# A change to a kernel

A Trainium2 kernel in raw Bass. Each change is traced through the code before it is run; then its result is given, and at the end why.

## The inputs

From the reference program:

~~~python
D_MODEL = 1024
BATCH = 1
SEQ = 128
DEPTH = 2
DEC_BATCH = 1
DEC_SEQ = 128
PAST_LEN = 128
GRID_W = 64
MIX_WIDTH = D_MODEL
HEAD_DIM = 64
ATT_WIDTH = MIX_WIDTH // 2
N_ATT_HEADS = ATT_WIDTH // HEAD_DIM
N_KV_HEADS = N_ATT_HEADS // 4
ML_WIDTH = MIX_WIDTH - ATT_WIDTH
N_ML_HEADS = 4
ML_HEAD_DIM = ML_WIDTH // N_ML_HEADS
MLSTM_CHUNK = 64
Q_BLOCK = 128
ROPE_BASE = 10000.0
N_EXPERTS = 16
N_EXPERT_GROUPS = 4
EXPERTS_PER_GROUP = N_EXPERTS // N_EXPERT_GROUPS
TOP_K = 2
D_EXPERT = 512
EPS = 1e-6
IN_WIDTHS = (ATT_WIDTH, N_KV_HEADS * HEAD_DIM, N_KV_HEADS * HEAD_DIM,
             ML_WIDTH, ML_WIDTH, ML_WIDTH, ML_WIDTH, 2 * N_ML_HEADS, 2 * N_ML_HEADS)
D_IN = sum(IN_WIDTHS)
kernel_name = 'hybrid_mlstm_gqa_grouped_moe_diffusion_step'
_drawn_inputs = setup_inputs
def setup_inputs(seed: int = 0) -> dict:
    key = jax.random.key(seed)
    ks = jax.random.split(key, 26)
    nrm = lambda k, shape, s=1.0: jax.random.normal(k, shape, jnp.float32) * s
    L = DEPTH
    return {
        'x_prompt': nrm(ks[0], (BATCH, SEQ, D_MODEL)),
        'x_sample': nrm(ks[1], (DEC_BATCH, DEC_SEQ, D_MODEL)),
        'c': nrm(ks[2], (DEC_BATCH, D_MODEL)),
        'cache_k': nrm(ks[3], (DEC_BATCH, L, PAST_LEN, N_KV_HEADS, HEAD_DIM)),
        'cache_v': nrm(ks[4], (DEC_BATCH, L, PAST_LEN, N_KV_HEADS, HEAD_DIM)),
        'state_C': nrm(ks[5], (DEC_BATCH, L, 2, N_ML_HEADS, ML_HEAD_DIM, ML_HEAD_DIM), 0.3),
        'state_n': nrm(ks[6], (DEC_BATCH, L, 2, N_ML_HEADS, ML_HEAD_DIM), 0.3),
        'state_m': nrm(ks[7], (DEC_BATCH, L, 2, N_ML_HEADS), 0.5),
        'c_ctx': nrm(ks[8], (D_MODEL,)),
        'w_mod': nrm(ks[9], (L, D_MODEL, 6 * D_MODEL), 0.5 * D_MODEL ** -0.5),
        'b_mod': nrm(ks[10], (L, 6 * D_MODEL), 0.02),
        'g_mix': 1.0 + nrm(ks[11], (L, D_MODEL), 0.1),
        'g_ffn': 1.0 + nrm(ks[12], (L, D_MODEL), 0.1),
        'w_in': nrm(ks[13], (L, D_MODEL, D_IN), D_MODEL ** -0.5),
        'b_igate': nrm(ks[14], (L, 2, N_ML_HEADS), 0.1),
        'b_fgate': jnp.linspace(3.0, 6.0, N_ML_HEADS, dtype=jnp.float32) + nrm(ks[15], (L, 2, N_ML_HEADS), 0.1),
        'g_q': 1.0 + nrm(ks[16], (L, HEAD_DIM), 0.1),
        'g_k': 1.0 + nrm(ks[17], (L, HEAD_DIM), 0.1),
        'g_mh': 1.0 + nrm(ks[18], (L, ML_WIDTH), 0.1),
        'w_out': nrm(ks[19], (L, MIX_WIDTH, D_MODEL), MIX_WIDTH ** -0.5),
        'w_router': nrm(ks[20], (D_MODEL, N_EXPERTS), D_MODEL ** -0.5),
        'b_router': nrm(ks[21], (N_EXPERTS,), 0.01),
        'w_e_gate': nrm(ks[22], (L, N_EXPERTS, D_MODEL, D_EXPERT), D_MODEL ** -0.5),
        'w_e_up': nrm(ks[23], (L, N_EXPERTS, D_MODEL, D_EXPERT), D_MODEL ** -0.5),
        'w_e_down': nrm(ks[24], (L, N_EXPERTS, D_EXPERT, D_MODEL), D_EXPERT ** -0.5),
    }
def setup_inputs(seed=0):
    import zlib
    import numpy as np
    out = dict(_drawn_inputs(seed))
    spreads = {}
    factors = {'g_q': 5.595, 'state_m': 2.681}
    for name, (base, spread) in spreads.items():
        noise = np.random.default_rng([zlib.crc32(name.encode()), seed]).standard_normal(out[name].shape)
        drawn = base * np.exp(spread * noise) if base else spread * noise
        out[name] = __import__('jax').numpy.asarray(drawn.astype(out[name].dtype))
    for name, factor in factors.items():
        out[name] = (out[name] * factor).astype(out[name].dtype)
    return out
~~~

## The kernel

This version passes the check below. Parts that the changes do not touch are left out, as marked.

~~~python
from contextlib import ExitStack
import numpy as np
import concourse.bass as bass
from concourse import mybir
F32 = mybir.dt.float32
I32 = mybir.dt.int32
BF16 = mybir.dt.bfloat16
ALU = mybir.AluOpType
ACT = mybir.ActivationFunctionType
AX_X = mybir.AxisListType.X
P = 128
D = 1024
KD = D // P
DEPTH = 2
NB = 2
TOK = NB * P
GRID_W = 64
HD = 64
NQ = 8
NKV = 2
MH = 4
# ... lines 22 to 34 left out
GATE0 = 2816
NG = 16
RING = 6
WB = 512
SECTIONS = 3
SEC = MOD // SECTIONS
SEC_SLOTS = 4
SEC_ROWS = KD // SEC_SLOTS
SEC_C = SEC // P
ROWS_L = MODC + KD + KD + MH + 8
A_GMIX, A_GFFN, A_GMH, A_N0 = MODC, MODC + KD, MODC + 2 * KD, MODC + 2 * KD + MH
# ... lines 46 to 52 stand in the diff
    t = np.arange(P)
    out = np.zeros((P, C_END), np.float32)
# ... lines 55 to 64 left out
    out[:, C_IOTA:C_IOTA + TOK] = np.arange(TOK)[None, :]
    out[:, C_TIE:C_TIE + 16] = (np.arange(4)[None, :] < np.arange(4)[:, None]).reshape(1, 16)
    for q in range(4):
        for e in range(NG):
            i, d, h = e // 8, e // 4 % 2, e % 4
# ... lines 70 to 77 stand in the diff
    plan = {}
    def put(key, bank, signalled=True):
        plan[key] = (bank, uses[bank], fulls[bank])
        uses[bank] += 1
        fulls[bank] += signalled
    for l in range(DEPTH):
        put(("rows", l), 6)
    for r in range(4):
        put(("x", r), r)
    put(("modrow", 0, 0), 7)
    put(("modcol", 0, 0), 7)
    for l in range(DEPTH):
        rot = [0]
# ... lines 91 to 96 stand in the diff
            for b in range(NB):
                turn((g, b))
# ... lines 99 to 106 stand in the diff
            turn(("ST", b))
        at = [0]
        def att(key):
            put((key, l), 4 + at[0] % 3)
# ... lines 111 to 124 left out
        for sec in later_sections(l):
# ... lines 126 to 142 left out
        for bank, n in enumerate((2 * (PAIRS - 1), PAIRS, 2 * PAIRS, 2 * PAIRS)):
            uses[bank] += n
            fulls[bank] += n
        for i in range(4):
            put((("y", i), l), 4 + i)
    for r in range(4):
        put(("out", r), r)
# ... lines 150 to 152 left out
def weight_plan():
# ... lines 154 to 156 left out
    def put(key):
        nonlocal n
        plan[key] = (n % RING, n // RING, last[n % RING])
        last[n % RING] = key
        n += 1
# ... lines 162 to 175 stand in the diff
            put(("expert", l, i))
        n += RING * (PAIRS - 1)
    return plan
def build(nc, t):
    banks, weights = bank_plan(), weight_plan()
    with ExitStack() as ctx:
        def sem(name):
            return ctx.enter_context(nc.semaphore(name))
        def sb(name, shape, dt=F32, where=ctx):
            return where.enter_context(nc.sbuf_tensor(name, shape, dt))
        ps = [ctx.enter_context(nc.psum_tensor(f"ps{i}", [P, 512], F32)) for i in range(8)]
        ring = sb("ring", [P, RING, KD * WB])
        cst = sb("cst", [P, C_END])
        ones = sb("ones", [P, P])
        eps = sb("eps", [P, 1])
        xT = sb("xT", [P, KD, TOK])
        hT = sb("hT", [P, KD, TOK])
        cT = sb("cT", [P, KD * NB + 30])
# ... lines 194 to 196 left out
        wg = sb("wg", [P, DEPTH * KD * NG + 16])
        wr = sb("wr", [P, KD, E])
        gbc = sb("gbc", [64, DEPTH, 2])
        gqk = sb("gqk", [P, DEPTH, 2, HD])
# ... lines 201 to 219 left out
        ident = cst[:, C_ID:C_ID + P]
        keep = cst[:, C_KEEP:C_KEEP + 2 * P].rearrange("p (d t) -> p d t", d=2)
        before = cst[:, C_BEFORE:C_BEFORE + P]
# ... lines 223 to 244 left out
        scans = prob[0:64, 8 * P:18 * P].rearrange("p (b q t) -> p b q t", b=NB, q=5)
        gl = prob[:, 18 * P:20 * P]
        on = qkr[:, :, 0:NQ * HD]
        inter_s = pT1.ap().rearrange("p i j k t -> p (i j k t)")[:, 0:4 * (MD + 1)].rearrange("p (n d e) -> p n d e", n=2, d=2)
        with ExitStack() as experts:
# ... lines 250 to 266 left out
            sscat = sb("sscat", [SLOTS, TOK], where=experts)
# ... lines 268 to 271 left out
        rowsin = prob[0:ROWS_L, 0:DEPTH * P].rearrange("p (l c) -> p l c", l=DEPTH)
        condr = prob[:, 1024:1024 + NB * KD].rearrange("p (b k) -> p b k", b=NB)
        conde = prob[:, 1280:1280 + NB * KD].rearrange("p (b k) -> p b k", b=NB)
        bank_full = [sem(f"bank_full{i}") for i in range(8)]
        bank_read = [sem(f"bank_read{i}") for i in range(8)]
        slot_landed = [sem(f"slot_landed{i}") for i in range(RING)]
        mod_read = sem("mod_read")
# ... lines 279 to 284 stand in the diff
                 "head_rstd ml_ready head_sum part_ready c0_ready logit_max logit_exp mask_ready pick_ready gates_ready "
                 "gpick_ready silu_exp silu_step").split()
        (ones_set, cond_exp, cond_silu, mod_ready, square_a, xr_ready, h_a, h_v, awr_ready, sdot_ready, log1p, scan_diff, scan_exp,
         decay_exp, decay_ready, qk_sq, qk_ssq, qk_rstd, qk_ready, score_max, kw_ready, head_ssq,
         head_rstd, ml_ready, head_sum, part_ready, c0_ready, logit_max, logit_exp, mask_ready, pick_ready, gates_ready,
         gpick_ready, silu_exp, silu_step) = (sem(n) for n in names)
        (spill_turn, spill_landed, spill_pick, spill_gathered, spill_in, spill_hidden, spill_exp, spill_silu,
         spill_act, spill_down, spill_back) = (
            [sem(f"{n}{l}") for l in range(DEPTH)] for n in (
                "spill_turn", "spill_landed", "spill_pick", "spill_gathered", "spill_in", "spill_hidden", "spill_exp",
                "spill_silu", "spill_act", "spill_down", "spill_back"))
        y_out, kv_out, m0_clear, eps_set = sem("y_out"), sem("kv_out"), sem("m0_clear"), sem("eps_set")
        def full(eng, key):
            bank, _, n = banks[key]
            eng.wait_ge(bank_full[bank], n + 1)
            return ps[bank]
# ... lines 301 to 333 left out
        def _(sp):
            w_mod = t["w_mod"].rearrange("l (p k) n -> l p k n", p=P)
            w_in = t["w_in"].rearrange("l (k p) n -> l p k n", p=P)
# ... lines 337 to 340 left out
            def expert_read(l, i, p):
                base = banks["moe_full", l]
                if i in (0, 1):
                    sp.wait_ge(bank_full[1], p + (base[1] + 1))
                elif i in (2, 3):
                    sp.wait_ge(bank_full[2], 2 * p + (base[2] + 1))
                else:
                    sp.wait_ge(bank_full[2], 2 * p + (base[2] + 2))
            def was_read(key):
                if key[0] == "mod":
                    _, ml, ms, i = key
                    if i < SEC_SLOTS - 1:
                        sp.wait_ge(mod_read, (SEC_SLOTS - 1) * (SECTIONS * ml + ms) + i + 1)
                    else:
                        full(sp, ("modcol", ml, ms))
                elif key[0] == "out":
                    full(sp, (("mix", 2 * key[2] + 1), key[1]))
                elif key[0] == "expert":
# ... lines 359 to 366 stand in the diff
                if last is not None:
                    was_read(last)
                elif slot == RING - 1:
                    taken(sp, ("x", 0), ("x", 1), ("x", 2), ("x", 3))
                dst = ring[:, slot, 0:KD * width].rearrange("p (k n) -> p k n", k=k)
# ... lines 372 to 389 stand in the diff
                    for i, (w, j, k) in enumerate(blocks):
                        slot, _, last = weights["expert", l, i]
# ... lines 392 to 395 left out
                        sp.dma_start(ring[:, slot, :].rearrange("p (k n) -> p k n", k=k),
                                     w[l, 2 * p + j]).then_inc(slot_landed[slot], 16)
                pair_loads(0)
                with sp.Fori(1, PAIRS) as p:
                    pair_loads(p)
                with sp.If(largest(sp, l) > SLOTS):
                    for i in SPILL_BLOCKS:
                        expert_read(l, i, PAIRS - 1)
                    with sp.Fori(0, E) as e:
                        sp.wait_ge(spill_turn[l], SPILLS * e + 1)
# ... lines 406 to 408 left out
                    sp.wait_ge(spill_turn[l], SPILLS * E + 1)
            for b, name in enumerate(("y_prompt", "y_sample")):
                for half in range(2):
                    taken(sp, ("out", 2 * b + half))
                sp.dma_start(t[name][0], otok[:, b, :]).then_inc(y_out, 16)
            sp.wait_ge(y_out, 16 * NB)
        @block.tensor
        def _(pe):
            def begin(key):
                bank, n, _ = banks[key]
                if n > 0:
                    pe.wait_ge(bank_read[bank], n)
                return ps[bank]
            def done(key, ins):
                ins.then_inc(bank_full[banks[key][0]], 1)
            def landed(key, p=0):
                slot, n, _ = weights[key]
                pe.wait_ge(slot_landed[slot], p * 16 + 16 * (n + 1))
                return ring[:, slot, :]
            def section_rows(l, s, *which):
                if 0 in which:
                    begin(("modrow", l, s))
                for i in which:
                    w = landed(("mod", l, s, i)).rearrange("p (k n) -> p k n", k=SEC_ROWS)
# ... lines 433 to 439 stand in the diff
                    else:
                        done(("modrow", l, s), mm)
            def section_columns(l, s):
                taken(pe, ("modrow", l, s))
                bank = begin(("modcol", l, s))
                for j in range(4):
                    mm = pe.transpose(bank[:, j * P:(j + 1) * P], mod_row(l, s)[:, j * P:(j + 1) * P], ident)
                done(("modcol", l, s), mm)
            def norm_sums(key, square, n, ks, first, last):
                if first:
                    begin(key)
                bank = ps[banks[key][0]]
                pe.wait_ge(square_a, 4 * n + ks[-1] // 2 + 1)
                for k in ks:
                    mm = pe.matmul(bank[:, 0:TOK], ones[:, :], square[:, k, :], start=first and k == ks[0],
# ... lines 455 to 457 left out
            def raw_logits(l, i):
# ... lines 459 to 463 left out
                for k in (2 * i, 2 * i + 1):
                    for b in range(NB):
                        q, c = 32 * (k % 4), (NB * k + b) * E
                        mm = pe.matmul(ps[4 + b][q:q + 32, 0:P], awr[:, c:c + 32], xT[:, k, b * P:(b + 1) * P],
                                       start=(k < 4), stop=(k >= 4))
                        if i == 3 and k == KD - 1:
                            done((("logits", b), l), mm)
            pe.wait_ge(const_in, 16)
            pe.wait_ge(ones_set, 3)
            pe.wait_ge(rows_in, 16 * ROW_LOADS * DEPTH)
            for l in range(DEPTH):
                bank = begin(("rows", l))
                done(("rows", l), pe.transpose(bank[:, 0:ROWS_L], rowsin[:, l, :], ident[0:ROWS_L, 0:ROWS_L]))
            pe.wait_ge(x_in, 16 * NB)
            for r in range(4):
                b, half = r // 2, r % 2
                bank = begin(("x", r))
                for k in range(4):
                    c = (4 * half + k) * P
# ... lines 483 to 490 stand in the diff
                    section_columns(0, 0)
                def project(g, which=range(NB), fresh=False):
                    _, width = PROJ[g]
                    w = landed((g, l))[:, 0:KD * width].rearrange("p (k n) -> p k n", k=KD)
                    for b in which:
                        bank = begin(((g, b), l))
# ... lines 497 to 502 left out
                        done(((g, b), l), mm)
                def project_turned(g, which):
                    w = landed((g, l)).rearrange("p (k n) -> p k n", k=KD)
                    for i in which:
                        bank = begin(((g, i), l))
                        for j in range(2):
                            h = 2 * i + j
                            for k in range(KD):
                                mm = pe.matmul(bank[:, j * TOK:(j + 1) * TOK], w[:, k, h * MD:(h + 1) * MD], hT[:, k, :],
# ... lines 512 to 518 stand in the diff
                    for k in range(KD):
                        q, c = 32 * (k % 4), (l * KD + k) * NG
                        mm = pe.matmul(bank[q:q + 32, 0:TOK], wg[:, c:c + 32], hT[:, k, :], start=(k < 4), stop=(k >= 4))
                    done(("gates", l), mm)
                def gate_rows():
                    bank = begin(("gateT", l))
                    taken(pe, ("gates", l))
                    for i in range(2):
                        c = C_SELG + 64 * i
                        mm = pe.matmul(bank[0:64, i * TOK:(i + 1) * TOK], cst[:, c:c + 64], gl, start=True, stop=True)
                    done(("gateT", l), mm)
                def scan_columns():
                    bank = begin(("scanT", l))
                    pe.wait_ge(scan_exp, l + 1)
                    for b in range(NB):
                        for q in range(4):
# ... lines 535 to 550 stand in the diff
                project_turned("mq", (1,))
# ... lines 552 to 560 stand in the diff
                    taken(pe, (("mk", b), l))
# ... lines 562 to 568 stand in the diff
                    for h in range(MH):
# ... lines 570 to 576 stand in the diff
                    pe.wait_ge(qk_ready, NB * l + b + 1)
                    for j in range(4):
                        mm = pe.transpose(bank[:, j * P:(j + 1) * P], qkr[:, b, j * P:(j + 1) * P], ident)
                    done((f"qT{b}", l), mm)
                    bank = begin((f"kT{b}", l))
                    for g in range(NKV):
# ... lines 583 to 585 left out
                        for i, src in enumerate(blocks):
                            at = (g * len(blocks) + i) * P
                            for half in range(2):
# ... lines 589 to 595 stand in the diff
                    par, g = i % 2, i // 2
                    for j in range(2):
# ... lines 598 to 604 stand in the diff
                    bank = begin((f"s0{par}", l))
                    for j in range(4):
# ... lines 607 to 613 stand in the diff
                    for n in range(4):
                        c = i * 512 + n * P
                        mm = pe.transpose(bank[:, n * P:(n + 1) * P], prob[:, c:c + P], ident)
                    done((f"p1{i}", l), mm)
                for par in range(2):
                    bank = begin((f"p0{par}", l))
                    taken(pe, (f"s0{par}", l))
                    for j in range(4):
                        c = (4 + par) * 512 + j * P
                        mm = pe.transpose(bank[:, j * P:(j + 1) * P], prob[:, c:c + P], ident)
                    done((f"p0{par}", l), mm)
                taken(pe, (("akv", 0), l), (("akv", 1), l))
                for g in range(NKV):
                    bank = begin((f"o1{g}", l))
# ... lines 628 to 648 left out
                def carried(h):
# ... lines 650 to 653 left out
                    done((("inter", h), l), mm)
                def turn_heads(b):
                    bank = begin((f"oT{b}", l))
                    taken(pe, (f"o{b}0", l), (f"o{b}1", l))
                    for j in range(4):
                        mm = pe.transpose(bank[:, j * P:(j + 1) * P], on[:, b, j * P:(j + 1) * P], ident)
                    done((f"oT{b}", l), mm)
# ... lines 661 to 665 left out
                for h in range(MH):
                    carried(h)
                    own(1, h)
# ... lines 669 to 675 stand in the diff
                    for d in range(2):
# ... lines 677 to 683 stand in the diff
                bank = begin(("shiftdot", l))
                for k in range(KD):
                    mm = pe.matmul(bank[0:NB, 0:E], modc[:, l % 2, 3 * KD + k, :], wr[:, k, :], start=(k == 0), stop=(k == KD - 1))
                done(("shiftdot", l), mm)
                for b in range(NB):
                    bank = begin((("mlT", b), l))
                    pe.wait_ge(ml_ready, NB * l + b + 1)
                    for h in range(MH):
                        mm = pe.transpose(bank[:, h * P:(h + 1) * P], og[:, b, h * MD:(h + 1) * MD], ident)
                    done((("mlT", b), l), mm)
                taken(pe, ("oT1", l), ("oT0", l))
                filler = l + 1 < DEPTH
                for i in range(4):
                    w = landed(("out", l, i // 2)).rearrange("p (k n) -> p k n", k=KD)
                    bank = begin((("mix", i), l))
# ... lines 699 to 755 left out
                def gather(p, half):
# ... lines 757 to 766 left out
                    mm.then_inc(bank_full[0 if bank is ps[0] else 3], 1)
# ... lines 768 to 892 left out
        def _(act):
# ... lines 894 to 908 left out
            def section_row(l, s):
                key = ("modrow", l, s)
                bank = full(act, key)
                act.activation(mod_row(l, s), bank[:, :], ACT.Copy).then_inc(free(key), 1)
# ... lines 913 to 925 left out
            def modulate(l, which, square, b, ks):
                for k in ks:
                    act.activation(hT[:, k, b * P:(b + 1) * P], square[:, k, b * P:(b + 1) * P], ACT.Identity,
                                   scale=amp[:, l % 2, which, k, b:b + 1],
                                   bias=modc[:, l % 2, 3 * KD * which + k, b:b + 1]).then_inc(h_a, 1)
            for l in range(DEPTH):
                if l > 0:
                    act.wait_ge(state_out, 16 * STATE_OUTS * l)
                squares(0, lambda i: [("x", r) for r in range(4)] if l == 0 else [(("y", i), l - 1)], sq)
                rms(l, 0)
                if l == 0:
                    section_row(0, 0)
# ... lines 938 to 942 left out
                    modulate(l, 0, sq, b, (2, 4, 6))
                for b in range(NB):
# ... lines 945 to 954 stand in the diff
                                    bias=gbc[:, l, 0:1]))
                act.activation(rows[:, 1, :, :].rearrange("p b t -> p (b t)"), bank[0:64, TOK:2 * TOK], ACT.Identity,
                               bias=gbc[:, l, 1:2]).then_inc(free(key), 1)
# ... lines 958 to 963 left out
                for b in range(NB):
                    ins = act.activation(scans[:, b, 2:5, :], scans[:, b, 2:5, :], ACT.Exp)
# ... lines 966 to 993 left out
                def exponent(i):
# ... lines 995 to 997 left out
                    for j, n in enumerate(heads_of(i)):
# ... lines 999 to 1002 left out
                    ins.then_inc(free(key), 1)
# ... lines 1004 to 1010 stand in the diff
                spread(("p12", l), pT1[:, 2, :, :, :].rearrange("p j k t -> p (j k t)"))
# ... lines 1012 to 1051 left out
                act.wait_ge(state_out, 16 * STATE_OUTS * (l + 1))
# ... lines 1053 to 1085 left out
                def pair(p, first=False, last=False):
                    act.wait_ge(bank_full[1], p + (base[1] + 1))
                    act.activation(ex[:, :], ps[1][:, :], ACT.Exp, scale=-1.0).then_inc(silu_exp, 1)
# ... lines 1089 to 1094 left out
                    act.activation(hidT[:, :, :].rearrange("p k c -> p (k c)"), ps[3][:, :], ACT.Copy).then_inc(bank_read[3], 1)
# ... lines 1096 to 1098 left out
                    act.activation(ye[:, 0:512], ps[3][:, :], ACT.Copy).then_inc(bank_read[3], 1)
# ... lines 1100 to 1114 left out
        def _(dve):
# ... lines 1116 to 1122 left out
            dve.memset(wg[:, DEPTH * KD * NG:], 0.0).then_inc(ones_set, 1)
# ... lines 1124 to 1128 left out
            dve.tensor_tensor(cT[:, 0:NB * KD].rearrange("p (k b) -> p b k", b=NB), condr, conde, ALU.mult).then_inc(cond_silu, 1)
# ... lines 1130 to 1133 left out
            def modulation_columns(l, s):
                key = ("modcol", l, s)
                bank = full(dve, key)
                c = SEC_C * s
                dve.tensor_tensor(modc[:, l % 2, c:c + SEC_C, :].rearrange("p (g j) b -> p g j b", g=4),
                                  bank[:, :].rearrange("p (j g r) -> p g j r", j=4, g=4)[:, :, :, 0:NB],
                                  per_col(cols[:, l, c:c + SEC_C].rearrange("p (g j) -> p g j", g=4), NB),
                                  ALU.add).then_inc(free(key), 1)
                taken(dve, key)
                if s != 1:
                    which, scale, g = (0, KD, A_GMIX) if s == 0 else (1, 4 * KD, A_GFFN)
                    dve.scalar_tensor_tensor(amp[:, l % 2, which, :, :], modc[:, l % 2, scale:scale + KD, :], 1.0,
                                             per_col(cols[:, l, g:g + KD], NB), ALU.add, ALU.mult).then_inc(mod_ready, 1)
# ... lines 1147 to 1167 left out
            def residual(l, name, gate, which=range(4)):
                for i in which:
                    key = ((name, i), l)
                    bank = full(dve, key)
                    for j in range(2):
                        for b in range(NB):
                            x = xT[:, 2 * i + j, b * P:(b + 1) * P]
                            c = j * TOK + b * P
                            ins = dve.scalar_tensor_tensor(x, bank[:, c:c + P], modc[:, l % 2, gate * KD + 2 * i + j, b:b + 1],
                                                           x, ALU.mult, ALU.add)
# ... lines 1178 to 1183 stand in the diff
                    step(dve.tensor_scalar(gqk[:, :, 0, :], gqk[:, :, 0, :], HD ** -0.5, None, ALU.mult))
                dve.wait_ge(log1p, l + 1)
                step(dve.scalar_tensor_tensor(rows[:, 1, :, :], rows[:, 1, :, :], 0.0, rows[:, 2, :, :], ALU.min, ALU.subtract))
                for b in range(NB):
                    for d in range(2):
                        q, way = slice(32 * d, 32 * d + 32), slice(None, None, 1 - 2 * d)
# ... lines 1190 to 1192 left out
                step(dve.tensor_tensor(scans[:, :, 1, :], rows[:, 0, :, :], rows[:, 3, :, :], ALU.subtract))
                for b in range(NB):
                    for d in range(2):
                        q, way = slice(32 * d, 32 * d + 32), slice(None, None, 1 - 2 * d)
                        note(dve.tensor_tensor_scan(scans[q, b, 0, way], scans[q, b, 1, way], scans[q, b, 1, way],
                                                         m0[q, l, b:b + 1], ALU.max, ALU.max))
                settle()
                for b in range(NB):
                    dve.tensor_scalar(scans[:, b, 2, :], scans[:, b, 0, :], -1.0, m0[:, l, b:b + 1], ALU.mult, ALU.add)
# ... lines 1202 to 1249 left out
                for b in range(NB):
                    heads = qkr[:, b, :].rearrange("p (h d) -> p h d", d=HD)
                    dve.tensor_tensor(heads[:, 0:NQ, :], heads[:, 0:NQ, :], repeat(gqk[:, l, 0, :], NQ), ALU.mult)
                    ins = dve.tensor_tensor(heads[:, NQ:, :], heads[:, NQ:, :], repeat(gqk[:, l, 1, :], NKV), ALU.mult)
# ... lines 1254 to 1260 left out
                for half in range(2):
                    pieces = [a.rearrange("p h (r s i) -> p h r s i", r=2, s=2) for a in (turned, heads)]
                    sin = cst[:, C_SIN:C_SIN + HD].rearrange("p (r s i) -> p r s i", r=2, s=2)
                    ins = dve.tensor_tensor(pieces[0][:, :, :, half, :], pieces[1][:, :, :, 1 - half, :],
# ... lines 1265 to 1273 left out
                for b in range(NB):
                    key = (("ST", b), l)
                    bank = full(dve, key)
                    for d in range(2):
                        ins = dve.tensor_tensor(W[:, d, :, b, :], bank[:, :].rearrange("p (h t) -> p h t", h=MH),
# ... lines 1279 to 1281 left out
                dve.wait_ge(layer_in, 16 * LAYER_LOADS * (l + 1))
# ... lines 1283 to 1288 left out
                for i in range(6):
                    key = (f"s1{i}", l) if i < 4 else (f"s0{i - 4}", l)
                    bank = full(dve, key)
# ... lines 1292 to 1298 stand in the diff
                    bank = full(dve, key)
                    dve.tensor_copy(dst, bank[:, :]).then_inc(free(key), 1)
# ... lines 1301 to 1354 left out
                dve.wait_ge(state_out, 16 * STATE_OUTS * (l + 1))
# ... lines 1356 to 1362 left out
                dve.tensor_tensor(awr[:, 0:KD * NB * E].rearrange("p (k b e) -> p k b e", k=KD, b=NB),
                                  per_col(amp[:, l % 2, 1, :, :], E),
                                  wr[:, :, :].unsqueeze(2).broadcast_to([P, KD, NB, E]), ALU.mult).then_inc(awr_ready, 1)
# ... lines 1366 to 1435 left out
                def pair(p, first=False):
# ... lines 1437 to 1442 left out
                    dve.tensor_tensor(ex[:, :], ps[1][:, :], ex[:, :], ALU.mult).then_inc(silu_step, 1)
# ... lines 1444 to 1455 left out
                    dve.tensor_copy(ye[:, 512:1024], ps[2][:, :]).then_inc(bank_read[2], 1)
# ... lines 1457 to 1459 left out
                def spill(e, c):
                    n = SPILLS * e + c + 1
                    dve.wait_ge(spill_turn[l], n)
                    for b in range(NB):
                        one = rt[:, R_POS, bass.ds(e + b * E, 1)].broadcast_to([P, SLOTS])
                        ins = dve.tensor_tensor(spick[:, b, :], cst[:, bass.ds(c * SLOTS + (C_IOTA + SLOTS), SLOTS)], one,
# ... lines 1466 to 1469 left out
                    for b in range(NB):
                        one = rt[:, R_G, bass.ds(e + b * E, 1)].broadcast_to([P, SLOTS])
                        ins = dve.tensor_tensor(sgate[:, b, :], spick[:, b, :], one, ALU.mult)
                    ins.then_inc(spill_pick[l], 1)
                    dve.wait_ge(spill_gathered[l], n)
                    dve.tensor_copy(xe[:, 0:4, :].rearrange("p k c -> p (k c)"), ps[0][:, :]).then_inc(spill_silu[l], 1)
                    dve.tensor_copy(sscat[:, :], ps[1][0:SLOTS, 0:TOK]).then_inc(spill_in[l], 1)
# ... lines 1477 to 1487 left out
                    dve.tensor_copy(ye[0:SLOTS, 0:512], ps[0][0:SLOTS, :]).then_inc(spill_silu[l], 1)
                    dve.tensor_copy(ye[0:SLOTS, 512:1024], ps[1][0:SLOTS, :]).then_inc(spill_back[l], 1)
# ... lines 1490 to 1500 left out
        def _(pool):
            def layer_loads(l):
# ... lines 1503 to 1526 stand in the diff
                for d in range(2):
# ... lines 1528 to 1539 left out
                if l + 1 < DEPTH:
# ... lines 1541 to 1547 left out
                pool.wait_ge(state_out, 16 * STATE_OUTS * (l + 1))
                pool.wait_ge(gates_ready, l + 1)
                pool.wait_ge(pick_ready, 2 * l + 2)
                for b in range(NB):
                    ins = pool.tensor_tensor(gpick[:, b, :, :], pick[:, b, :, :],
                                             per_col(rt[:, R_G, b * E:(b + 1) * E], SLOTS), ALU.mult)
                ins.then_inc(gpick_ready, 1)
            pool.wait_ge(kv_out, 32 * DEPTH)
# ... lines 1556 to 1575 left out
~~~

## The check

Each version is built for the chip and then run in the instruction-level simulator with its race detector on. The run must end, and the outputs must be finite and agree with the reference within bounds. A version can fail by a data race, a semaphore race, a deadlock, NaN or inf, wrong values, a read of memory that it has not written, or a refusal by the build. The simulator fills memory that was never written with NaN and refuses most reads of bytes that still belong to an earlier tile.

## Change 1, to the kernel above

~~~diff
--- before.py
+++ after.py
@@ -46,7 +46,7 @@
 C_ID, C_KEEP, C_BEFORE, C_COS, C_SIN, C_IOTA, C_TIE, C_SELG, C_SELR, C_END = (
     0, 128, 384, 512, 576, 640, 640 + TOK, 656 + TOK, 784 + TOK, 800 + TOK)
 SPILLS = TOK // SLOTS - 1
-ROW_LOADS, SMALL_LOADS, LAYER_LOADS, STATE_OUTS = 5, 12, 3, 4
+ROW_LOADS, GATE_LOADS, SMALL_LOADS, LAYER_LOADS, STATE_OUTS = 5, 6, 7, 3, 4
 XR_STEPS, HA_STEPS, HV_STEPS = 5, 24, 8
 R_LOG, R_E, R_SEL, R_T, R_IN2, R_W, R_GS, R_MASK, R_G, R_POS, R_X = range(11)
 def shape_constants():
@@ -70,8 +70,10 @@
             out[32 * q + e, C_SELG + 64 * i + 32 * d + h] = 1.0
             out[32 * q + e, C_SELR + e] = 1.0
     return out
+def early_sections(l):
+    return [(l, 1)] if l > 0 else []
 def later_sections(l):
-    return [(l, 1), (l, 2)] + ([(l + 1, 0)] if l + 1 < DEPTH else [])
+    return ([(l, 1)] if l == 0 else []) + [(l, 2)] + ([(l + 1, 0)] if l + 1 < DEPTH else [])
 def bank_plan():
     uses = [0] * 8
     fulls = [0] * 8
@@ -91,6 +93,9 @@
         def turn(key):
             put((key, l), rot[0] % 4)
             rot[0] += 1
+        for sec in early_sections(l):
+            put(("modrow", *sec), 2)
+            put(("modcol", *sec), 2)
         put(("ssq1", l), 6 if l == 0 else 3)
         put(("gates", l), 4)
         for g in PROJ:
@@ -99,8 +104,8 @@
         put(("gateT", l), 5)
         put(("scanT", l), 6)
         for d in range(2):
-            put((("mrow", d, 0), l), 4)
-            put((("mrow", d, 1), l), 5)
+            put((("mrow", d, 0), l), 4 + 2 * d)
+            put((("mrow", d, 1), l), 5 + 2 * d)
         for b in range(NB):
             turn(("mkT", b))
         for b in range(NB):
@@ -162,14 +167,17 @@
     for i in range(SEC_SLOTS):
         put(("mod", 0, 0, i))
     for l in range(DEPTH):
+        for sec in early_sections(l):
+            for i in range(SEC_SLOTS):
+                put(("mod", *sec, i))
         for g in PROJ:
             put((g, l))
-        for sec in later_sections(l)[:2]:
+        for sec in [sec for sec in later_sections(l) if sec[0] == l]:
             for i in range(SEC_SLOTS):
                 put(("mod", *sec, i))
         for i in range(2):
             put(("out", l, i))
-        for sec in later_sections(l)[2:]:
+        for sec in [sec for sec in later_sections(l) if sec[0] > l]:
             for i in range(SEC_SLOTS):
                 put(("mod", *sec, i))
         for i in range(RING):
@@ -279,6 +287,7 @@
         dve_step, act_step = sem("dve_step"), sem("act_step")
         const_in, x_in, cond_in, rows_in, small_in = (sem(n) for n in (
             "const_in", "x_in", "cond_in", "rows_in", "small_in"))
+        gate_in = sem("gate_in")
         layer_in, state_out = sem("layer_in"), sem("state_out")
         names = ("ones_set cond_exp cond_silu mod_ready square_a xr_ready h_a h_v awr_ready sdot_ready log1p scan_diff scan_exp "
                  "decay_exp decay_ready qk_sq qk_ssq qk_rstd qk_ready score_max kw_ready head_ssq "
@@ -359,8 +368,8 @@
                     expert_read(key[1], key[2], PAIRS - 1)
                 else:
                     full(sp, ((key[0], 1), key[1]))
-            def load_section(l, s):
-                for i in range(SEC_SLOTS):
+            def load_section(l, s, which=range(SEC_SLOTS)):
+                for i in which:
                     load(("mod", l, s, i), w_mod[l, :, SEC_ROWS * i:SEC_ROWS * (i + 1), s * SEC:(s + 1) * SEC], k=SEC_ROWS)
             def load(key, src, width=WB, k=KD):
                 slot, _, last = weights[key]
@@ -372,18 +381,21 @@
                 sp.dma_start(dst, src).then_inc(slot_landed[slot], 16)
             sp.dma_start(condr[:, 0, :], t["c_ctx"].rearrange("(p k) -> p k", k=KD)).then_inc(cond_in, 16)
             sp.dma_start(condr[:, 1, :], t["c"][0].rearrange("(p k) -> p k", k=KD)).then_inc(cond_in, 16)
+            load_section(0, 0, (0,))
+            sp.dma_start(cst[:, 0:P], t["constants"][:, 0:P]).then_inc(const_in, 16)
             for b, name in enumerate(("x_prompt", "x_sample")):
                 sp.dma_start(xtok[:, b, :], t[name][0]).then_inc(x_in, 16)
-            sp.dma_start(cst[:, :], t["constants"]).then_inc(const_in, 16)
-            load_section(0, 0)
+            load_section(0, 0, (1, 2, 3))
             for l in range(DEPTH):
+                for sec in early_sections(l):
+                    load_section(*sec)
                 for g, (c0, width) in PROJ.items():
                     load((g, l), w_in[l, :, :, c0:c0 + width], width)
-                for sec in later_sections(l)[:2]:
+                for sec in [sec for sec in later_sections(l) if sec[0] == l]:
                     load_section(*sec)
                 for i in range(2):
                     load(("out", l, i), w_out[l, :, :, i * WB:(i + 1) * WB])
-                for sec in later_sections(l)[2:]:
+                for sec in [sec for sec in later_sections(l) if sec[0] > l]:
                     load_section(*sec)
                 blocks = ((w_gate, 0, KD), (w_gate, 1, KD), (w_up, 0, KD), (w_up, 1, KD), (w_down, 0, KF), (w_down, 1, KF))
                 def pair_loads(p):
@@ -433,7 +445,7 @@
                     for k in range(SEC_ROWS):
                         c = NB * (SEC_ROWS * i + k)
                         for g in range(4):
-                            mm = pe.matmul(ps[7][32 * g:32 * g + 32, :], cT[:, c:c + 32], w[:, k, g * WB:(g + 1) * WB],
+                            mm = pe.matmul(ps[banks["modrow", l, s][0]][32 * g:32 * g + 32, :], cT[:, c:c + 32], w[:, k, g * WB:(g + 1) * WB],
                                            start=(c == 0), stop=(c == NB * (KD - 1)))
                     if i < SEC_SLOTS - 1:
                         mm.then_inc(mod_read, 1)
@@ -483,8 +495,12 @@
                     mm = pe.transpose(bank[:, k * P:(k + 1) * P], xtok[:, b, c:c + P], ident)
                 done(("x", r), mm)
             for l in range(DEPTH):
+                for sec in early_sections(l):
+                    section_rows(*sec, 0, 1)
                 for i in range(4):
                     norm_sums(("ssq1", l), sq, 2 * l, (2 * i, 2 * i + 1), i == 0, i == 3)
+                for sec in early_sections(l):
+                    section_rows(*sec, 2)
                 if l == 0:
                     pe.wait_ge(cond_silu, 1)
                     section_rows(0, 0, 0, 1, 2, 3)
@@ -512,7 +528,9 @@
                                                start=(k == 0), stop=(k == KD - 1))
                         done(((g, i), l), mm)
                 def gates():
-                    pe.wait_ge(small_in, 16 * SMALL_LOADS)
+                    pe.wait_ge(gate_in, 16 * GATE_LOADS)
+                    if l > 0:
+                        pe.wait_ge(small_in, 16 * SMALL_LOADS)
                     pe.wait_ge(h_a, HA_STEPS * l + 8)
                     pe.wait_ge(h_v, HV_STEPS * l + 8)
                     bank = begin(("gates", l))
@@ -535,16 +553,23 @@
                             c = (4 * b + q) * 64
                             mm = pe.transpose(bank[:, c:c + 64], scans[:, b, 1 + q, :], ident[0:64, 0:64])
                     done(("scanT", l), mm)
-                def max_rows(d):
+                def max_rows():
                     for i in range(2):
-                        bank = begin((("mrow", d, i), l))
+                        for d in range(2):
+                            begin((("mrow", d, i), l))
                         for j in range(2):
-                            r = 32 * d + 2 * i + j
-                            mm = pe.matmul(bank[:, j * TOK:(j + 1) * TOK], ident[0:64, r:r + 1].broadcast_to([64, P]),
-                                           scans[:, :, 0, :], start=True, stop=True)
-                        done((("mrow", d, i), l), mm)
+                            for d in range(2):
+                                key, r, q = (("mrow", d, i), l), 32 * d + 2 * i + j, slice(32 * d, 32 * d + 32)
+                                mm = pe.matmul(ps[banks[key][0]][:, j * TOK:(j + 1) * TOK], ident[q, r:r + 1].broadcast_to([32, P]),
+                                               scans[q, :, 0, :], start=True, stop=True)
+                                if j == 1:
+                                    done(key, mm)
                 project("mk", (0,), fresh=True)
+                for sec in early_sections(l):
+                    section_rows(*sec, 3)
                 project("mk", (1,), fresh=True)
+                for sec in early_sections(l):
+                    section_columns(*sec)
                 gates()
                 project_turned("mq", (0,))
                 gate_rows()
@@ -552,9 +577,8 @@
                 project("mv")
                 project("aq")
                 scan_columns()
-                max_rows(0)
+                max_rows()
                 project("akv")
-                max_rows(1)
                 project("mo")
                 for b in range(NB):
                     bank = begin((("mkT", b), l))
@@ -562,7 +586,13 @@
                     for h in range(MH):
                         mm = pe.transpose(bank[:, h * P:(h + 1) * P], mk[:, b, h * MD:(h + 1) * MD], ident)
                     done((("mkT", b), l), mm)
-                section_rows(l, 1, 0)
+                def filling(*which):
+                    for n in which:
+                        if l == 0:
+                            section_rows(l, 1 + n // SEC_SLOTS, n % SEC_SLOTS)
+                        elif n % 2 == 0:
+                            section_rows(l, 2, n // 2)
+                filling(0)
                 for b in range(NB):
                     bank = begin((("ST", b), l))
                     taken(pe, (("mkT", b), l), (("mq", 0), l), (("mq", 1), l))
@@ -570,7 +600,7 @@
                         mm = pe.matmul(bank[:, h * P:(h + 1) * P], mkT[:, b, h, :], mqT[:, b, h, :],
                                        start=True, stop=True)
                     done((("ST", b), l), mm)
-                section_rows(l, 1, 1, 2)
+                filling(1, 2)
                 pe.wait_ge(layer_in, 16 * LAYER_LOADS * (l + 1))
                 for b in (1, 0):
                     bank = begin((f"qT{b}", l))
@@ -589,7 +619,7 @@
                                 mm = pe.matmul(bank[64 * half:64 * half + 64, at:at + P], src, ident,
                                                start=True, stop=True)
                     done((f"kT{b}", l), mm)
-                section_rows(l, 1, 3)
+                filling(3)
                 taken(pe, ("qT1", l), ("kT1", l))
                 for i in range(4):
                     bank = begin((f"s1{i}", l))
@@ -598,7 +628,7 @@
                         mm = pe.matmul(bank[:, j * TOK:(j + 1) * TOK], qT[64 * par:64 * par + 64, 1, 2 * g + j, :],
                                        kT1[64 * par:64 * par + 64, g, :], start=True, stop=True)
                     done((f"s1{i}", l), mm)
-                    if i == 1:
+                    if i == 1 and l == 0:
                         section_columns(l, 1)
                 taken(pe, ("qT0", l), ("kT0", l))
                 for par in range(2):
@@ -607,7 +637,7 @@
                         mm = pe.matmul(bank[:, j * P:(j + 1) * P], qT[64 * par:64 * par + 64, 0, j, :],
                                        kT0[64 * par:64 * par + 64, j // 2, :], start=True, stop=True)
                     done((f"s0{par}", l), mm)
-                section_rows(l, 2, 0)
+                filling(4)
                 for i in range(4):
                     bank = begin((f"p1{i}", l))
                     taken(pe, (f"s1{i}", l))
@@ -669,7 +699,7 @@
                     if h < 2:
                         turn_heads(1 - h)
                     if h == 1:
-                        section_rows(l, 2, 1)
+                        filling(5)
                 pe.wait_ge(kw_ready, 2 * (l + 1))
                 for h in range(MH):
                     bank = begin((("C", h), l))
@@ -677,7 +707,7 @@
                         mm = pe.matmul(bank[:, d * (MD + 1):(d + 1) * (MD + 1)], kw[:, d, h, :], mv[:, 0, h, :],
                                        start=True, stop=True)
                     done((("C", h), l), mm)
-                section_rows(l, 2, 2, 3)
+                filling(6, 7)
                 bank = begin(("nT", l))
                 taken(pe, (("C", MH - 1), l))
                 done(("nT", l), pe.transpose(bank[0:8, 0:P], Cn[:, :, MD], ident))
@@ -945,10 +975,12 @@
                     key = (("mk", b), l)
                     bank = full(act, key)
                     act.activation(mk[:, b, :], bank[:, :], ACT.Copy, scale=float(MD) ** -0.5).then_inc(free(key), 1)
+                    for sec in early_sections(l)[b:]:
+                        section_row(*sec)
                 key = ("gates", l)
                 bank = full(act, key)
                 act.activation(gl, bank[:, 0:TOK], ACT.Copy).then_inc(free(key), 1)
-                act.wait_ge(small_in, 16 * SMALL_LOADS)
+                act.wait_ge(gate_in, 16 * GATE_LOADS)
                 key = ("gateT", l)
                 bank = full(act, key)
                 note(act.activation(rows[:, 0, :, :].rearrange("p b t -> p (b t)"), bank[0:64, 0:TOK], ACT.Identity,
@@ -1004,7 +1036,8 @@
                 def spread(key, dst):
                     bank = full(act, key)
                     act.activation(dst, bank[:, :], ACT.Copy).then_inc(free(key), 1)
-                section_row(l, 1)
+                if l == 0:
+                    section_row(l, 1)
                 for i in range(6):
                     exponent(i)
                 spread(("p10", l), pT1[:, 0, :, :, :].rearrange("p j k t -> p (j k t)"))
@@ -1178,6 +1211,8 @@
                     ins.then_inc(free(key), 1)
             for l in range(DEPTH):
                 normalise(l)
+                for sec in early_sections(l):
+                    modulation_columns(*sec)
                 dve.memset(mv[:, :, :, MD:MD + 1], 1.0)
                 if l == 0:
                     dve.wait_ge(small_in, 16 * SMALL_LOADS)
@@ -1292,7 +1327,8 @@
                     few = heads_of(i)
                     dve.tensor_reduce(peaks[:, int(i < 4), few.start:few.stop:2], bank[:, :].rearrange("p (h k) -> p h k", h=len(few)),
                                       AX_X, ALU.max, negate=True).then_inc(score_max, 1)
-                modulation_columns(l, 1)
+                if l == 0:
+                    modulation_columns(l, 1)
                 for key, dst in ((("p11", l), pT1[:, 1, :, :, :].rearrange("p j k t -> p (j k t)")),
                                  (("p13", l), pT1[:, 3, :, :, :].rearrange("p j k t -> p (j k t)")),
                                  (("p01", l), pT0[:, 1, :, :].rearrange("p j t -> p (j t)"))):
@@ -1503,24 +1539,29 @@
                 pool.dma_start(C0[:, :, 0:MD], t["state_C"][0, l].rearrange("a h d e -> d (a h) e")).then_inc(layer_in, 16)
                 pool.dma_start(ck[:, :], t["cache_k"][0, l].rearrange("s g d -> s (g d)")).then_inc(layer_in, 16)
                 pool.dma_start(cv[:, :, 0:HD], t["cache_v"][0, l]).then_inc(layer_in, 16)
-            for l in range(DEPTH):
-                pool.dma_start(wg[:, l * KD * NG:(l + 1) * KD * NG].rearrange("p (k n) -> p k n", k=KD), t["w_in"][l].rearrange("(k p) n -> p k n", p=P)[:, :, GATE0:GATE0 + NG])\
-                    .then_inc(small_in, 16)
-            pool.dma_start(gqk[:, :, 0, :], t["g_q"].partition_broadcast(P)).then_inc(small_in, 16)
-            pool.dma_start(gqk[:, :, 1, :], t["g_k"].partition_broadcast(P)).then_inc(small_in, 16)
+            def gate_weights(l):
+                return pool.dma_start(wg[:, l * KD * NG:(l + 1) * KD * NG].rearrange("p (k n) -> p k n", k=KD),
+                                      t["w_in"][l].rearrange("(k p) n -> p k n", p=P)[:, :, GATE0:GATE0 + NG])
+            pool.wait_ge(slot_landed[weights["mod", 0, 0, 3][0]], 16)
+            gate_weights(0).then_inc(gate_in, 16)
+            pool.dma_start(cst[:, P:], t["constants"][:, P:]).then_inc(gate_in, 16)
             pool.wait_ge(m0_clear, 1)
+            for d in range(2):
+                for i, name in enumerate(("b_igate", "b_fgate")):
+                    pool.dma_start(gbc[32 * d:32 * d + MH, :, i], t[name][:, d, :].rearrange("l h -> h l"),
+                                   allow_slow_non_contiguous=True).then_inc(gate_in, 16)
             for d in range(2):
                 pool.dma_start(m0[32 * d:32 * d + MH, :, 1], t["state_m"][0, :, d, :].rearrange("l h -> h l"),
                                allow_slow_non_contiguous=True).then_inc(small_in, 16)
-                for i, name in enumerate(("b_igate", "b_fgate")):
-                    pool.dma_start(gbc[32 * d:32 * d + MH, :, i], t[name][:, d, :].rearrange("l h -> h l"),
-                                   allow_slow_non_contiguous=True).then_inc(small_in, 16)
+            gate_weights(1).then_inc(small_in, 16)
+            pool.dma_start(gqk[:, :, 0, :], t["g_q"].partition_broadcast(P)).then_inc(small_in, 16)
+            pool.dma_start(gqk[:, :, 1, :], t["g_k"].partition_broadcast(P)).then_inc(small_in, 16)
             layer_loads(0)
             pool.dma_start(wr[:, :, :], t["w_router"].rearrange("(k p) n -> p k n", p=P)).then_inc(small_in, 16)
             pool.dma_start(brt[:, :], t["b_router"].partition_broadcast(P)).then_inc(small_in, 16)
             for l in range(DEPTH):
                 if l == 0:
-                    pool.wait_ge(const_in, 16)
+                    pool.wait_ge(gate_in, 16 * GATE_LOADS)
                 for b in range(NB):
                     taken(pool, (("aq", b), l), (("akv", b), l))
                     pool.tensor_tensor(qkr[:, b, :], qk[:, b, 0:QW], qk[:, b, 0:QW], ALU.mult).then_inc(qk_sq, 1)
~~~

### Trace

1. The diff, hunk by hunk.
- Constants: `SMALL_LOADS` goes from 12 to 7, and `GATE_LOADS` = 6 is new.
- `early_sections` is new: section (1,1) moves to the head of layer 1. `later_sections` loses it for l=1.
- `bank_plan`: modrow and modcol of (1,1) go to bank 2. The `mrow` keys of d=1 move from banks 4,5 to 6,7.
- `weight_plan` and the `sp` loads: the four blocks of (1,1) come before `PROJ`.
- `gate_in` is a new semaphore.
- `sp` head: after the two `condr` loads mod block 0 goes first, then only `cst[:, 0:P]` on `const_in`, then x, then blocks 1 to 3.
- `section_rows`: the bank is taken from the plan.
- PE: section (1,1) is placed around the norm and `mk`; `gates()` waits `gate_in`, and `small_in` only for l>0; `max_rows` is merged with K=32; `filling` replaces the fixed section calls.
- ACT: `section_row` is early for l=1, and the wait before `gateT` is `gate_in`.
- DVE: `modulation_columns(1,1)` is early.
- Pool: loads are reordered and split over `gate_in` and `small_in`, and its constants wait becomes `gate_in`.

2. Load counts. `gate_in` gets `gate_weights(0)`, `cst[:, P:]`, and 2x2 loads of `gbc`, which is 6. `small_in` gets 2 of `m0`, `gate_weights(1)`, 2 of `gqk`, `wr`, `brt`, which is 7. Every wait asks for the full total, so the order in which the DMAs complete does not matter. Closed.

3. Who reads `cst[:, P:]` early? `gate_rows` uses `C_SELG` after `gates()` has waited `gate_in`. ACT waits `gate_in` before `gateT`, and DVE's `dve.wait_ge(log1p, l + 1)` follows ACT. Pool waits `gate_in` before the first `qk_sq`. The early transposes use only `ident`, columns 0 to 127, under `const_in`. The printed readers close; the first `gbc` reads are ACT's, behind `gate_in`.

4. Ring of six. l=0: mod (0,0) i=0..3 take slots 0..3. Pool's `slot_landed[weights["mod", 0, 0, 3][0]] >= 16` waits the first load of slot 3; SP issues it without needing Pool. No cycle at the start. In layer 1 the loads are mod (1,1) 0..3, then projections. The slot of block 3 is needed again six loads later, and waits `full(sp, ("modcol", 1, 1))`. PE reaches `section_columns(1,1)` after `mk`, which is the load directly behind block 3, so nothing circles.

5. `mod_read` order. PE streams (0,0), (0,1), (0,2), (1,0), (1,1), (1,2). The formula gives 3*(3*1+1)+i+1 = 13..15 for (1,1) and 16..18 for (1,2), still monotone. `filling` at l=0 covers n=0..3 as section 1 and n=4..7 as section 2. At l=1, n=0,2,4,6 give blocks 0,1,2,3 of section 2. The calls `filling(0)`, `(1, 2)`, `(3)`, `(4)`, `(5)`, `(6, 7)` reach all of them. Closed.

6. Bank 2 in layer 1. Plan order is modrow, modcol, then the third turn, `mq` 0. On PE: rows 0,1, norm in bank 3, row 2, `mk` b=0 in bank 0, row 3, `mk` b=1 in bank 1, columns in bank 2, gates, `mq`. ACT runs `section_row(1,1)` at b=0, as `early_sections(l)[0:]` has one item and `[1:]` none. Row 3 does not wait on `mk` b=1. DVE's modcol read comes after `normalise`. No cycle. The writes go to `modc[:, 1, ...]`, the other parity from layer 0.

7. `max_rows`. `ident[q, r:r+1]` with q = 32d..32d+31 and r inside q is one-hot, and `scans[q, :, 0, :]` matches it in partitions, K=32, M=128, N=256. Row tiles 0 and 1 run at once, but go to banks 4/5 and 6/7. The Trainium skill's PSUM page says two row tiles may not write one bank together; here they never share one. The `begin` of bank 6 waits the reads of `scanT`. Legal.

8. `gates()` at l=0. Which bytes of `wg` does it read? The operand is `wg[:, c:c + 32]` with `c = (l * KD + k) * NG`, 32 columns although `NG` = 16.
- k=0: c=0, columns 0..31.
- k=3: c=48, columns 48..79.
- k=7: c=112, columns 112..143.
`gate_weights(0)` writes columns 0..127. Columns 128..143 are the first 16 columns of layer 1, written only by `gate_weights(1)`. The memset of the tail starts at `DEPTH * KD * NG` = 256, which pads layer 1 and not layer 0.

9. Is the write of columns 128..143 ordered before that read? It is `gate_weights(1).then_inc(small_in, 16)`. At l=0 PE passes only `pe.wait_ge(gate_in, 16 * GATE_LOADS)`, since `small_in` is behind `if l > 0`. The old line waited `small_in` with both layers' loads counted in it.
Could another wait carry the order?
- `h_a` and `h_v` >= 8 come from modulation. DVE's `small_in` wait is after `normalise(0)`, and ACT now waits `gate_in` only, after `gates`.
- `begin(("gates", 0))` is the first use of bank 4, so it waits for no reader.
- `landed(("mk", 0))` is a load of SP that reuses no bytes of Pool.
- `gate_in` itself: Pool issues `gate_weights(1)` after all six gate loads and two `m0` loads. Six completions say nothing about a DMA issued later; the DMA page of the Trainium skill names only the completion semaphore as the order.
So nothing orders the k=7 read with the write.

10. Does the overlap matter, since layer 1's columns land in rows 16..31 of quadrant 3? The matmul still reads those SBUF bytes. If they have not been written, the run can fail on a read of memory that it has not written, whatever the zero selectors of `gate_rows` would make of the result. If they have landed by luck, the values are finite and ignored through the zeros. What the read meets therefore depends on time, while the missing edge exists on every schedule.

11. The same test on the other k of layer 0: k=6 ends at column 127, inside `gate_weights(0)`. Layer 1 waits `small_in`, and k=7 there reads the memset pad behind `ones_set`. Only the one read is exposed.

12. Weighing. Banks, ring slots, counts and the merged max rows hold. The single fault is PE's read of `wg[:, 128:144]` in layer 0 against the Pool-issued DMA of `gate_weights(1)`, with no wait between. A read of memory not yet written is a possible companion if the read comes before the landing, but the unordered pair is certain. The forecast is a data race report on `wg`.

Verdict before the run: it fails with a data race (chance of passing: 4 in 100).

### Result

The version failed with a data race.

~~~text
RaceCondition: Single-core race (core 0)
READ(wg) without proper synchronization with prior op WRITE(wg) that updates small_in to 48, but this READ only waited on small_in >= 0. The prior op is SDMA packets on SWDGE queue 0 (qPoolDynamic) engines 0,1,2,3,4,5,6,7,8,9,10,11,12,13,14,15 (#8 on engine 0).
Prior Instruction I-4468 :  PL DMACopy out=[dt.float32@wg_set+128:[[272, 128], [16, 8], [1, 16]]] in=[dt.float32@in_w_in_set+2902784:[[2832, 128], [362496, 8], [1, 16]]] queue=qPoolDynamic mode=Copy oob_is_err=True cce_op=AluOpType.bypass single_packet=False ant_dge_precooked=False  update:S[small_in]+=16
Current Instruction I-455 :  PE Matmult out=[dt.float32@ps4_set+49152:[[512, 32], [1, 256]]] in=[dt.float32@hT_set+1792:[[2048, 128], [1, 256]], dt.float32@wg_set+112:[[272, 128], [1, 32]]] start_tensor_calc=False stop_tensor_calc=True tile_size=(128, 32) tile_position=(0, 96)  update:S[bank_full4]++1
~~~

## Trying a fix

Steps 8 and 9 found this fault: the message's `wg_set+112` with 32 columns is the k=7 read, and `wg_set+128` is `gate_weights(1)`, raising `small_in` to 48. The repair tried counts that load in the gate total that PE awaits.

~~~diff
--- before.py
+++ after.py
@@ -47,5 +47,5 @@
     0, 128, 384, 512, 576, 640, 640 + TOK, 656 + TOK, 784 + TOK, 800 + TOK)
 SPILLS = TOK // SLOTS - 1
-ROW_LOADS, GATE_LOADS, SMALL_LOADS, LAYER_LOADS, STATE_OUTS = 5, 6, 7, 3, 4
+ROW_LOADS, GATE_LOADS, SMALL_LOADS, LAYER_LOADS, STATE_OUTS = 5, 7, 6, 3, 4
 XR_STEPS, HA_STEPS, HV_STEPS = 5, 24, 8
 R_LOG, R_E, R_SEL, R_T, R_IN2, R_W, R_GS, R_MASK, R_G, R_POS, R_X = range(11)
@@ -1554,5 +1554,5 @@
                 pool.dma_start(m0[32 * d:32 * d + MH, :, 1], t["state_m"][0, :, d, :].rearrange("l h -> h l"),
                                allow_slow_non_contiguous=True).then_inc(small_in, 16)
-            gate_weights(1).then_inc(small_in, 16)
+            gate_weights(1).then_inc(gate_in, 16)
             pool.dma_start(gqk[:, :, 0, :], t["g_q"].partition_broadcast(P)).then_inc(small_in, 16)
             pool.dma_start(gqk[:, :, 1, :], t["g_k"].partition_broadcast(P)).then_inc(small_in, 16)
~~~

`gate_in` now has seven loads and `small_in` six, and every printed wait asks for the whole total, so the k=7 read follows both writes of its columns. No load awaits its own readers, so no cycle arises, and no space is added. `wr`, `brt`, `gqk` and `m0` stay behind DVE's `small_in` wait. The remaining risk is a second fault hidden behind the first, likely in left-out uses of early section buffers or constants. Chance of passing: 83 in 100.

The patched version passed the check.

The run confirms that counting `gate_weights(1)` on `gate_in` orders the reported read; the patched version was not run on a chip. The patch cures the fault and keeps the rest of the change. It gives up part of the split: layer 0's gate matmuls again wait for layer 1's weights. Another place to mend is the layout of `wg`, with a zeroed pad of 16 columns behind each layer's block (not run). The run shows no second fault.

## Why change 1 failed

A DMA's data is known to have landed only when its semaphore has its full count, a rule of the Trainium skill's DMA page. By that rule a load that an operand touches has to be known to have landed before its reader runs, for example by being counted in a total that the reader awaits, directly or through another engine that waited for it, even where the extra columns carry nothing of use. The first kernel read the same columns safely, because `pe.wait_ge(small_in, 16 * SMALL_LOADS)`, with 12 loads, covered both weight loads in both layers.

On a chip the order is missing too. The extra products reach only output partitions 112..127, which `C_SELG` multiplies by zero, so finite stale bytes vanish and NaN or inf would spread. Which bytes would lie there is not settled (not run).

The trace in hindsight. The forecast was right. Steps 8 and 9 decided it and hold. Steps 4 and 6 take the order of `PROJ` (`mk` directly behind block 3, `mq` on the third turn), whose definition is left out, so they rest partly on inference. Step 3 speaks only for printed `cst` readers. The patched version adds no direct wait on `gate_in` to DVE and passes, so the order that reaches DVE through other engines, likely by `log1p`, is enough in the simulator. It also keeps the early section, the ring order and the merged `max_rows`, so those doubts are settled for the simulator only. The unwritten read of step 10 was not run.

To carry over. When loads of one buffer are split over two semaphores, work out each reader's full operand width at the last index of each block: a read padded beyond its own block can reach bytes that now belong to the other semaphore.
